# A change to a kernel

A Trainium2 kernel in Tile. Each change is traced through the code before it is run; then its result is given, and at the end why.

## The inputs

From the reference program:

~~~python
D_MODEL = 1024
BATCH = 1
SEQ = 1024
DEPTH = 1
MEM_LEN = 256
EXPAND = 2
D_MIX = EXPAND * D_MODEL
GLA_HEADS = 4
GLA_HEAD_K = 128
GLA_HEAD_V = 256
GLA_KEY_WIDTH = GLA_HEADS * GLA_HEAD_K
GLA_VAL_WIDTH = GLA_HEADS * GLA_HEAD_V
GLA_LOWRANK = 16
GLA_GATE_TAU = 16.0
HGRN_HEADS = 4
HGRN_HEAD_DIM = 128
HGRN_WIDTH = HGRN_HEADS * HGRN_HEAD_DIM
LB_FLOOR = 1e-30
XATTN_HEADS = 4
XATTN_HEAD_DIM = 128
XATTN_WIDTH = XATTN_HEADS * XATTN_HEAD_DIM
SPLIT_SIZES = (GLA_KEY_WIDTH, GLA_KEY_WIDTH, GLA_VAL_WIDTH, GLA_LOWRANK,
               HGRN_WIDTH, HGRN_WIDTH, HGRN_WIDTH,
               XATTN_WIDTH,
               D_MIX)
D_IN_PROJ = 6160
CHUNK = 16
NORM_EPS = 1e-6
PLE_DIM = 256
CHUNK_2 = 128
A_GROUPS = 8
A_GROUP_DIM = D_MODEL // A_GROUPS
A_WIDTH = A_GROUPS * A_GROUP_DIM
B_HEADS = 8
B_QK_DIM = 64
B_V_DIM = 2 * B_QK_DIM
B_QK_WIDTH = B_HEADS * 2 * B_QK_DIM
B_WIDTH = B_HEADS * B_V_DIM
Q_BLOCK = 128
ROPE_THETA = 10000.0
LN_EPS = 1e-5
RMS_EPS = 1e-5
def setup_inputs(seed=0):
    out = dict(first_inputs(seed))
    for name, value in second_inputs(seed + 1).items():
        if name != "x":
            out[name + "_2"] = value
    return out
def setup_inputs(seed=0):
    import zlib
    import numpy as np
    out = dict(_drawn_inputs(seed))
    spreads = {}
    factors = {'gla_b_gate': 3.449,
     'a_ln_g_2': 35.718,
     'a_ln_b_2': 64.0,
     'a_b_s_2': 8.0,
     'b_lam_q1_2': 3.693,
     'b_lam_k1_2': 8.0,
     'b_lam_q2_2': 64.0,
     'b_lam_k2_2': 64.0,
     'b_subln_g_2': 8.0}
    for name, (base, spread) in spreads.items():
        noise = np.random.default_rng([zlib.crc32(name.encode()), seed]).standard_normal(out[name].shape)
        drawn = base * np.exp(spread * noise) if base else spread * noise
        out[name] = __import__('jax').numpy.asarray(drawn.astype(out[name].dtype))
    for name, factor in factors.items():
        out[name] = (out[name] * factor).astype(out[name].dtype)
    return out
~~~

## The kernel

This version passes the check below. Parts that the changes do not touch are left out, as marked.

~~~python
import math
from contextlib import ExitStack, contextmanager
import numpy as np
import concourse.bass as bass
import concourse.tile as tile
from concourse import mybir
from concourse.masks import make_identity
from concourse._compat import with_exitstack
F32 = mybir.dt.float32
F32R = mybir.dt.float32r
I32 = mybir.dt.int32
U8 = mybir.dt.uint8
AF = mybir.ActivationFunctionType
ALU = mybir.AluOpType
AX = mybir.AxisListType
PSUM = bass.MemoryType.PSUM
P = 128
D = 1024
S = 1024
KT = D // P
NT = S // P
HALF = 512
EPS1 = 1e-6
ALPHA = 2.0 ** 0.25
def _fm(w, c0):
    k = w.shape[0] // P
    return w[:, c0:c0 + P].reshape(k, P, P).transpose(1, 0, 2).reshape(P, k * P)
def _tm(w, c0, half):
    x = w[half * 512:(half + 1) * 512, c0:c0 + 256]
    return x.reshape(4, P, 256).transpose(1, 0, 2).reshape(P, 1024)
def _rm(w, k):
    return w[k * P:(k + 1) * P, :]
GQ, GK, GV, GLR, HQ, HF, HI, XQ, GATE = 0, 512, 1024, 2048, 2064, 2576, 3088, 3600, 4112
UNITS = [("x", h) for h in range(4)] + [("g", h) for h in range(4)] + [("h", h) for h in range(4)]
# ... lines 35 to 40 left out
    def proj(u):
        kind, h = u
        if kind == "x":
            return [_fm(w_in, XQ + h * P)]
        if kind == "g":
            return [_fm(w_in, GQ + h * P), _fm(w_in, GK + h * P),
                    _tm(w_in, GV + h * 256, 0), _tm(w_in, GV + h * 256, 1)]
        r = [_fm(w_in, HF + h * P), _fm(w_in, HQ + h * P)]
        if h % 2 == 0:
            r += [_tm(w_in, HI + h * P, 0), _tm(w_in, HI + h * P, 1)]
        return r
    def mixed(u):
        kind, h = u
        return {"x": (1536 + h * P, 1), "g": (h * 256, 2), "h": (1024 + h * P, 1)}[kind]
    def gates(u):
        c0, n = mixed(u)
        return [_fm(w_in, GATE + c0 + f * P) for f in range(n)]
    def wout(u):
        c0, n = mixed(u)
        return [_rm(w_out, c0 // P + f) for f in range(n)]
# ... lines 61 to 73 left out
def level_masks():
    j = np.arange(P)[:, None]
    m = np.zeros((P, 8, 64), bool)
    for l in range(7):
        half = 1 << l
        i = np.arange(64)
        pos = (i // half) * 2 * half + half + i % half
        m[:, l] = ((j // (2 * half)) == (pos // (2 * half))[None]) & ((j % (2 * half)) < half)
        if l == 0:
            m[:, 0] |= (j == pos[None])
    m[:, 7] = j == (2 * np.arange(64))[None]
    return m.reshape(P, 512).astype(np.float32)
def columns(v):
    return np.ascontiguousarray(np.asarray(v).reshape(-1, P).T)
class Ctx:
    pass
def mm3(nc, ps, terms):
    n, done = len(terms), []
    for i, (lh, ll, rh, rl) in enumerate(terms):
        done.append(nc.tensor.matmul(ps, lhsT=lh, rhs=rh, start=i == 0, stop=False))
        done.append(nc.tensor.matmul(ps, lhsT=lh, rhs=rl, start=False, stop=False))
        done.append(nc.tensor.matmul(ps, lhsT=ll, rhs=rh, start=False, stop=i == n - 1))
    return done
def f32(ap):
    return ap.bitcast(F32)
def split(nc, h, l, x, eng=None):
    nc.scalar.activation(h, x, AF.Copy)
    (eng or nc.gpsimd).tensor_tensor(l, x, f32(h), ALU.subtract)
def weight_piece(c, src, dst=None, eng=None):
    raw = c.raw.tile([P, 1024], F32, name="wraw", tag="wraw")
    c.nc.sync.dma_start(raw, src)
    if dst is None:
        dst = (c.wp.tile([P, 1024], F32R, name="wh", tag="wh", bufs=3), c.wp.tile([P, 1024], F32R, name="wl", tag="wl", bufs=3))
    split(c.nc, *dst, raw, eng)
    return dst
@with_exitstack
def first_block(ctx, tc, c, ins, y, q_dram):
    nc = tc.nc
    hpool = ctx.enter_context(tc.tile_pool(name="h", bufs=1))
    c.ps1 = ctx.enter_context(tc.tile_pool(name="ps1", bufs=3, space=PSUM))
    c.ps2 = ctx.enter_context(tc.tile_pool(name="ps2", bufs=3, space=PSUM))
    c.raw = ctx.enter_context(tc.tile_pool(name="raw1", bufs=2))
    c.masks = hpool.tile([P, 512], U8, name="masks")
    wp = c.wp
    wst = ins["ws1"]
    c.wi = 0
    def piece(dst=None, eng=None):
        c.wi += 1
        return weight_piece(c, wst[c.wi - 1], dst, eng)
    def fm(ps, w, xh, xl, n=KT):
        h, l = w
        mm3(nc, ps, [(h[:, k * P:(k + 1) * P], l[:, k * P:(k + 1) * P], xh[k], xl[k]) for k in range(n)])
    def tm(ps, w2, xh, xl, t):
        terms = []
        for k in range(KT):
            h, l = w2[k // 4]
            kk = k % 4
            terms.append((xh[k][:, t * P:(t + 1) * P], xl[k][:, t * P:(t + 1) * P],
                          h[:, kk * 256:(kk + 1) * 256], l[:, kk * 256:(kk + 1) * 256]))
        mm3(nc, ps, terms)
    hxH = [c.hx.tile([P, KT, HALF], F32R, name=f"hH{s}", tag=f"H{s}") for s in range(2)]
    hxL = [c.hx.tile([P, KT, HALF], F32R, name=f"hL{s}", tag=f"L{s}") for s in range(2)]
# ... lines 136 to 138 left out
    def evac_hl(dh, dl, ps, scale_ap):
        nc.scalar.activation(dh, ps, AF.Copy, scale=scale_ap)
        nc.vector.scalar_tensor_tensor(dl, ps, scale_ap, f32(dh), op0=ALU.mult, op1=ALU.subtract)
    HH = [[hH[k][s] for k in range(KT)] for s in range(2)]
    HL = [[hL[k][s] for k in range(KT)] for s in range(2)]
    cur = Ctx()
    late = []
    NTMP = 5
    def tmp(tag, n=HALF, bufs=2, dt=F32):
        return cur.pool.tile([P, n], dt, name=tag, tag=tag, bufs=bufs)
    def T(n=HALF):
        return tmp("t", HALF, NTMP)[:, :n]
    def U():
        return tmp("u", HALF, 3)
    def a_tile():
        return c.ps1.tile([P, 512], F32, name="mm", tag="a")
    def b_tile(name):
        return c.ps2.tile([P, 512], F32, name=name, tag="b")
    def project(dst_fn):
        w = piece()
        for s in range(2):
            ps = a_tile()
            fm(ps, w, HH[s], HL[s])
            dst_fn(s, ps)
    def project_tm(dst_fn):
        w2 = (piece(), piece())
        for t2 in range(4):
            ps = a_tile()
            for i in range(2):
                t = 2 * t2 + i
                s, tt = t // 4, t % 4
                tm(ps[:, i * 256:(i + 1) * 256], w2, HH[s], HL[s], tt)
            dst_fn(t2, ps)
    def soft_parts(ps, bias):
        ab = U()
        if bias is None:
            nc.scalar.activation(ab, ps, AF.Abs)
        else:
            nc.scalar.activation(ab, ps, AF.Abs, bias=bias)
        nc.scalar.activation(ab, ab, AF.Exp, scale=-1.0)
        nc.scalar.activation(ab, ab, AF.Ln, bias=1.0)
        return ab
    def gates(nf, place=0):
        gT = []
        for f in range(nf):
            g2 = [tmp(f"gt{f + place}{s}", bufs=1) for s in range(2)]
            def dst(s, ps):
                ab = soft_parts(ps, None)
                nc.vector.scalar_tensor_tensor(ab, ps, 0.0, ab, op0=ALU.min, op1=ALU.subtract)
                nc.scalar.activation(ab, ab, AF.Exp)
                nc.vector.tensor_tensor(g2[s], ps, ab, ALU.mult)
            project(dst)
            gT.append(g2)
        return gT
    def finish(un, s, ons, o_src, wcol):
        for on, (ap, r) in zip(ons, o_src):
            nc.scalar.activation(on, ap, AF.Copy, scale=r)
        def rest():
            for f, g in enumerate(un.g):
                pt = b_tile("tr")
                for ch, on in enumerate(ons):
                    nc.tensor.transpose(pt[:, ch * P:(ch + 1) * P], on[:, f * P:(f + 1) * P], c.ident)
                nc.vector.scalar_tensor_tensor(g[s], pt, c.vec[:, wcol + f:wcol + f + 1], g[s], op0=ALU.mult, op1=ALU.mult)
        late.append(rest)
# ... lines 203 to 221 left out
    def square_sums(ot, ss):
        ons = []
        for ch in range(4):
            on = tmp("on", 256, 4)[:, :ot[ch].shape[-1]]
            nc.scalar.activation(on, ot[ch], AF.Square, accum_out=ss[:, ch:ch + 1])
            ons.append(on)
        return ons
    def new_o():
        return c.ps2.tile([P, 512], F32, name="o", tag="o", bufs=2)
    def new_v():
        return [cur.pool.tile([P, 4, 256], F32, name="v", tag="v", bufs=3) for s in range(2)]
    def project_v(v):
        project_tm(lambda t2, ps: nc.scalar.activation(
            v[t2 // 2][:, 2 * (t2 % 2):2 * (t2 % 2) + 2, :], ps.rearrange("p (t e) -> p t e", t=2), AF.Copy))
    qsc = 128.0 ** -0.5
    class Xattn:
        nf = 1
        def __init__(self, h):
            self.h = h
        def proj(self):
            self.q = [tmp("q", bufs=3) for s in range(2)]
            project(lambda s, ps: nc.scalar.activation(self.q[s], ps, AF.Copy))
        def mix(self, s, hook):
# ... lines 245 to 249 left out
            for c2 in range(2):
                sc = c.ps2.tile([P, 512], F32, name="sc", tag="b")
# ... lines 252 to 265 left out
                pt = c.ps2.tile([P, 512], F32, name="tr", tag="b")
# ... lines 267 to 282 left out
    def scan_half(s, qT, kT, bT, gs, v, dv, S_sb, o_tiles, hook):
        at = AT[c.at_i % 2]
        c.at_i += 1
        at4 = at.rearrange("p (c i) -> p c i", c=4)
        def half_views(t, m):
            v5 = t.rearrange("p (n t m) -> p n t m", t=2, m=m)
            return v5[:, :, 0, :], v5[:, :, 1, :]
        def flat(ap):
            return ap.rearrange("p a b -> p (a b)")
        def prep(l):
            if l == 7:
                return kT, half_views(qT, 1)[0]
            X = T()
            if l == 1:
                Y = T()
# ... lines 298 to 369 left out
        nc.scalar.activation(kd, kd, AF.Exp, scale=gs)
# ... lines 371 to 373 left out
        nc.scalar.activation(qI, bT, AF.Exp, scale=gs)
# ... lines 375 to 378 left out
        pt = b_tile("tr")
# ... lines 380 to 397 left out
    def running(dst, src):
        for ch in range(4):
            sl = slice(ch * P, (ch + 1) * P)
            nc.vector.tensor_tensor_scan(dst[:, sl], cur.ones, src[:, sl], 0.0, ALU.mult, ALU.add)
    class Gla:
        nf = 2
        def __init__(self, h):
            self.h = h
        def proj(self):
# ... lines 407 to 414 left out
            for s in range(2):
# ... lines 416 to 418 left out
                z = U()
                nc.vector.tensor_scalar(z, ps, bias, 0.0, op0=ALU.add, op1=ALU.min)
                nc.gpsimd.tensor_tensor(z, z, ln1, ALU.subtract)
                running(self.b[s], z)
            project(lambda s, ps: nc.scalar.activation(self.q[s], ps, AF.Copy, scale=qsc))
            project(lambda s, ps: nc.vector.tensor_copy(self.k[s], ps))
            project_v(self.v)
            self.S = tmp("S", 256, 1)
        def mix(self, s, hook):
            o2 = [new_o(), new_o()]
            ot = [o2[ch // 2][:, (ch % 2) * 256:(ch % 2) * 256 + 256] for ch in range(4)]
            scan_half(s, self.q[s], self.k[s], self.b[s], 1.0 / 16.0, self.v[s], 256, self.S, ot, hook)
            ss = tmp("ssu", 4)
            ons = square_sums(ot, ss)
            r = rstd_of(cur.pool, ss, 4, 1.0 / 256, EPS1, "g")
            finish(self, s, ons, [(ot[ch], r[:, ch:ch + 1]) for ch in range(4)], c.o_gnw)
    class Hgrn:
        nf = 1
        def __init__(self, h, even=None):
            self.h, self.even = h, even
        def proj(self):
# ... lines 440 to 445 left out
            def fgate(s, ps):
                ln1 = soft_parts(ps, None)
                zp = U()
                nc.vector.scalar_tensor_tensor(zp, ps, 0.0, ln1, op0=ALU.max, op1=ALU.add)
                nc.scalar.activation(self.k[s], zp, AF.Exp, scale=-1.0, bias=b0)
                lo = ln1
                nc.vector.scalar_tensor_tensor(lo, ps, 0.0, ln1, op0=ALU.min, op1=ALU.subtract)
                hi = U()
                nc.vector.tensor_scalar(hi, lo, b0, a0, op0=ALU.add, op1=ALU.max)
                nc.vector.tensor_scalar(lo, lo, b0, a0, op0=ALU.add, op1=ALU.min)
                nc.gpsimd.tensor_tensor(lo, lo, hi, ALU.subtract)
                nc.scalar.activation(lo, lo, AF.Exp)
# ... lines 458 to 460 left out
            project(fgate)
            project(lambda s, ps: nc.scalar.activation(self.q[s], ps, AF.Copy))
            if self.even is None:
                self.v = new_v()
                project_v(self.v)
            else:
                self.v = self.even.v
            self.S = tmp("S", 256, 1)
        def mix(self, s, hook):
            o2 = new_o()
            ot = [o2[:, ch * P:(ch + 1) * P] for ch in range(4)]
            f0 = (self.h % 2) * P
            scan_half(s, self.q[s], self.k[s], self.b[s], 1.0, self.v[s][:, :, f0:f0 + P], 128, self.S, ot, hook)
            ss = tmp("ssu", 4)
            ons = square_sums(ot, ss)
            r = rstd_of(cur.pool, ss, 4, 1.0 / 128, EPS1, "g")
            finish(self, s, ons, [(ot[ch], r[:, ch:ch + 1]) for ch in range(4)], c.o_hnw)
    def lowrank():
        G = cur.G = cur.pool.tile([P, S], F32R, name="G")
        WU = cur.WU = cur.pool.tile([P, 512], F32R, name="WU")
        nc.vector.memset(f32(G), 0.0)
        nc.vector.memset(f32(WU), 0.0)
        wl = T(P)
        nc.sync.dma_start(wl, ins["w_glr"])
        wlh = tmp("t", HALF, NTMP, F32R)[:, :P]
        wll = tmp("t", HALF, NTMP, F32R)[:, :P]
        nc.vector.tensor_copy(wlh, wl)
        nc.vector.tensor_tensor(wll, wl, f32(wlh), ALU.subtract)
        wu = T()[:16]
        nc.sync.dma_start(wu, ins["w_up"])
        nc.vector.tensor_copy(WU[0:16], wu)
        nc.vector.tensor_copy(WU[32:48], wu)
# ... lines 493 to 501 left out
    def norm_rows(src, dst, name):
        ss = tmp("ssn", 2, 3)
        for i in range(2):
            nc.scalar.activation(dst[i], src[:, i * HALF:(i + 1) * HALF], AF.Square, accum_out=ss[:, i:i + 1])
        nc.vector.tensor_tensor(ss[:, 0:1], ss[:, 0:1], ss[:, 1:2], ALU.add)
        r = rstd_of(cur.pool, ss[:, 0:1], 1, 1.0 / D, EPS1, name)
        for i in range(2):
            nc.vector.tensor_scalar(dst[i], src[:, i * HALF:(i + 1) * HALF], r[:, 0:1], None, op0=ALU.mult)
    def transposed(rows, k, dh, dl, w):
        n = len(rows) * P
        ps = c.ps2.tile([P, 512], F32, name="tr", tag="b")
        for t, r in enumerate(rows):
            j = k % 4
            nc.tensor.transpose(ps[:, t * P:(t + 1) * P], r[k // 4][:, j * P:(j + 1) * P], c.ident)
        evac_hl(dh, dl, ps[:, :n], w)
    def prologue():
        mt = [cur.pool.tile([P, D], F32, name="v", tag="v", bufs=3) for t in range(2)]
        for t in range(2):
            nc.sync.dma_start(mt[t], ins["mem"][t * P:(t + 1) * P])
        for t in range(NT):
            (nc.sync if t < 2 else nc.gpsimd).dma_start(y[t], ins["x"][t * P:(t + 1) * P])
        mh = [tmp("t", HALF, NTMP, F32R) if k < NTMP else tmp("u", HALF, 3, F32R) for k in range(KT)]
        mH = [m[:, :256] for m in mh]
        mL = [m[:, 256:] for m in mh]
        rows = []
        for t in range(2):
            r = [tmp("b", bufs=3), tmp("gt0%d" % t, bufs=1)]
            norm_rows(mt[t], r, "m")
            rows.append(r)
        for k in range(KT):
            transposed(rows, k, mH[k], mL[k], c.vec[:, c.o_mnw + k:c.o_mnw + k + 1])
        c.mkT = cur.pool.tile([P, 4, 256], F32, name="v", tag="v", bufs=3)
        c.mv = cur.pool.tile([P, 2, 512], F32, name="v", tag="v", bufs=3)
        for s in range(2):
            rows = []
            for t in range(4 * s, 4 * s + 4):
                r = [tmp("q", bufs=3), tmp("k", bufs=3)] if t % 2 == 0 else [tmp("b", bufs=3), tmp("gt1%d" % (t // 2 % 2), bufs=1)]
                norm_rows(y[t], r, "x")
                rows.append(r)
            for k in range(KT):
                transposed(rows, k, hH[k][s], hL[k][s], c.vec[:, c.o_nw + k:c.o_nw + k + 1])
        for h in range(4):
            ps = a_tile()
            fm(ps[:, :256], piece(), mH, mL)
            nc.vector.tensor_copy(c.mkT[:, h], ps[:, :256])
        for g in range(2):
            w2 = (piece(), piece())
            ps = a_tile()
            for t in range(2):
                tm(ps[:, t * 256:(t + 1) * 256], w2, mH, mL, t)
            nc.vector.tensor_copy(c.mv[:, :, g * 256:(g + 1) * 256], ps.rearrange("p (t e) -> p t e", t=2))
    ug = tc.tile_pool(name="ug", bufs=1)
    cur.pool = ug.__enter__()
    nc.scalar.preload_act_table_set("natural_log_exp_and_others")
    cur.ones = cur.pool.tile([P, P], F32, name="ones")
    nc.gpsimd.memset(cur.ones, 1.0)
    AT = [cur.pool.tile([P, HALF], F32, name=f"AT{i}") for i in range(2)]
# ... lines 559 to 566 left out
    lbt = cur.pool.tile([P, 20], F32, name="lbt")
# ... lines 568 to 574 left out
    nc.vector.tensor_scalar(A0, lb, 1e-30, None, op0=ALU.max)
    nc.scalar.activation(A0, A0, AF.Ln, scale=float(2.0 ** 50))
    nc.vector.tensor_scalar(A0, A0, -50.0 * math.log(2.0), None, op0=ALU.add)
    nc.scalar.activation(B0, lb, AF.Ln, bias=1.0, scale=-1.0)
    units = []
    for kind, h in UNITS:
        units.append(Xattn(h) if kind == "x" else Gla(h) if kind == "g" else Hgrn(h, units[-1] if h % 2 else None))
    units[0].proj()
    STEP = 10000
    base = tc.cur_priority
    last = units[-1]
    for i, un in enumerate(units):
        base += STEP
        @contextmanager
        def beside(offset=STEP // 2):
            tc.cur_priority, p0 = base + offset, tc.cur_priority
            yield
            tc.cur_priority = p0
        def first():
            if late:
                late.pop()()
            with beside():
                if i:
                    outproj(units[i - 1].g)
                if un is not last:
                    un.g = gates(un.nf)
        def second():
            late.pop()()
        tc.cur_priority = base
        if un is not last:
            un.mix(0, first)
            un.mix(1, second)
            tc.cur_priority = base + STEP * 3 // 4
            units[i + 1].proj()
            if units[i + 1] is last:
                last.g = gates(last.nf, 1)
    XH = [None, None]
    XL = [None, None]
# ... lines 613 to 615 left out
    def ple_weights():
        PW = [c.hx.tile([P, 4, 1024], F32R, name="PW", tag=tag) for tag in ("H1", "L1")]
        for k in range(4):
            piece((PW[0][:, k], PW[1][:, k]), nc.vector if k == 1 else nc.gpsimd)
        return PW
    def ple_products(PW, tiles, acc):
        for t in tiles:
            js = slice(t * P, (t + 1) * P)
            qt = cur.pool.tile([P, D], F32, name="v", tag="v", bufs=3)
            for n in range(2):
                cs = slice(n * HALF, (n + 1) * HALF)
                ps = acc()
                mm3(nc, ps, [(PW[0][:, k, js], PW[1][:, k, js], PW[0][:, 2 + k, cs], PW[1][:, 2 + k, cs]) for k in range(2)])
                nc.scalar.activation(qt[:, cs], ps, AF.Copy, scale=0.5 / ALPHA)
            nc.sync.dma_start(q_dram[js], qt)
    def final_norm(t):
        ss = tmp("ssf", 2)
        yh = [y[t][:, i * HALF:(i + 1) * HALF] for i in range(2)]
        for i in range(2):
            nc.scalar.activation(tmp("q", bufs=3), yh[i], AF.Square, accum_out=ss[:, i:i + 1])
        nc.vector.tensor_tensor(ss[:, 0:1], ss[:, 0:1], ss[:, 1:2], ALU.add)
        r = rstd_of(cur.pool, ss[:, 0:1], 1, 1.0 / D, EPS1, "f")
        for i in range(2):
            nc.vector.scalar_tensor_tensor(yh[i], yh[i], r[:, 0:1], fw[i], op0=ALU.mult, op1=ALU.mult)
    def x1_half(s):
        for t in range(4 * s, 4 * s + 4):
            final_norm(t)
        XH[s] = c.hx.tile([P, KT, HALF], F32R, name=f"XH{s}", tag=f"H{s}")
        XL[s] = c.hx.tile([P, KT, HALF], F32R, name=f"XL{s}", tag=f"L{s}")
        for t in range(4 * s, 4 * s + 4):
            j = (t % 4) * P
            for kk in range(2):
                ps = a_tile()
                for i in range(4):
                    k = 4 * kk + i
                    nc.tensor.transpose(ps[:, i * P:(i + 1) * P], y[t][:, k * P:(k + 1) * P], c.ident)
                dh = XH[s][:, 4 * kk:4 * kk + 4, j:j + P]
                dl = XL[s][:, 4 * kk:4 * kk + 4, j:j + P]
# ... lines 654 to 656 left out
    def ple_gate(g, t2, w2):
        s = t2 // 2
        ps = a_tile()
        for i in range(2):
            tm(ps[:, i * 256:(i + 1) * 256], w2, [XH[s][:, k] for k in range(KT)], [XL[s][:, k] for k in range(KT)], 2 * (t2 % 2) + i)
        cs = slice(256 * g, 256 * (g + 1))
        sg = U()
        def rest(src):
            q = T()
            nc.scalar.dma_start(q.rearrange("p (t e) -> p t e", t=2),
                                q_dram[2 * t2 * P:(2 * t2 + 2) * P, cs].rearrange("(t p) e -> p t e", p=P))
            nc.scalar.activation(sg, src, AF.Tanh, scale=0.5)
            nc.vector.scalar_tensor_tensor(sg, sg, 1.0, q, op0=ALU.add, op1=ALU.mult)
            for i in range(2):
                yc = y[2 * t2 + i][:, cs]
                nc.vector.tensor_tensor(yc, yc, sg[:, i * 256:(i + 1) * 256], ALU.add)
        if g or s:
            rest(ps)
            return None
        nc.scalar.activation(sg, ps, AF.Copy)
        return lambda: rest(sg)
    early = []
    wg = []
    NP = 4
    def first():
        late.pop()()
        with beside():
            outproj(units[-2].g)
            wg.append(ple_weights())
            ple_products(wg[0], range(NP), a_tile)
    def second():
        late.pop()()
        with beside():
            wg.extend(outproj(last.g, (0,)))
            x1_half(0)
            w0 = (piece(), piece())
            early.extend(ple_gate(0, t2, w0) for t2 in range(2))
            wg.append(w0)
    tc.cur_priority = base
    last.mix(0, first)
    last.mix(1, second)
    with beside(STEP // 2 + 500):
        ple_products(wg[0], range(NP, NT), new_o)
    late.pop()()
    outproj(last.g, (1,), wg[1:2])
    x1_half(1)
    for e in early:
        e()
    for g in range(4):
        w2 = (piece(), piece()) if g else wg[2]
        for t2 in range(0 if g else 2, 4):
            ple_gate(g, t2, w2)
    for t in range(NT):
        nc.sync.dma_start(c.z_dram[t * P:(t + 1) * P], y[t])
    ug.__exit__(None, None, None)
    return XH, XL
BF16 = mybir.dt.bfloat16
EPS2 = 1e-5
LAM0 = 0.8 - 0.6 * math.exp(-0.3 * 0)
UA, VA, ZA, QH, KH, VH, ZB, GA, GB = (1024 * i for i in range(9))
def ahead(first, second, n=8):
    first(0)
    for i in range(n):
        if i + 1 < n:
            first(i + 1)
        second(i)
def order_b(gate, product):
    for e in range(8):
        product(e)
        if 2 <= e < 6:
            gate(e + 2)
def beside(h):
    if h < 0:
        return [("v", 0), ("k", 0), ("q", 0)]
    if h == 6:
        return [("z", 6), ("k", 7), ("q", 7), ("g", 0)]
    if h == 7:
        return [("z", 7), ("g", 1), ("g", 2), ("g", 3)]
    return [("k", h + 1), ("v", h + 1), ("q", h + 1)] if h % 2 else [("z", h), ("k", h + 1), ("z", h + 1), ("q", h + 1)]
def pace(tc, h, steps, dense):
    if not steps:
        return
    order = [0]
    for b in range(7):
        order += [2 * b + 2, 2 * b + 1]
    order.append(15)
    n = len(dense)
    info = mybir.DependencyInfo(mybir.DependencyClass.NoSync, mybir.DependencyReason.DATA)
    last = -1
    for j, m in enumerate(dense):
        k = PACE(h, j, n) if PACE else -1
        if k > last and k < 16:
            tc.add_manual_dep(m.ins, steps[order[k]].ins.name, info, reason="pace")
            last = k
def PACE(h, j, n):
    return min(15, int(19 * j / n) - 1) if h == 7 else int(16 * j / n) - 1 if h == 6 else -1
def stream2(w_in, w_a, w_b, w_out):
    out = []
    def tm(w, c0):
        out.extend([_tm(w, c0, 0), _tm(w, c0, 1)])
    def fm(w, c0):
        return lambda i: out.append(_fm(w, c0 + i * P))
    for h0 in range(-1, 8):
        for what, h in beside(h0):
            if what == "v":
                tm(w_in, VH + h * P)
            else:
                out.append(_fm(w_in, {"k": KH, "q": QH, "z": ZB, "g": GB}[what] + h * P))
    order_b(fm(w_in, GB), fm(w_b, 0))
    for g in range(4):
        tm(w_in, VA + 256 * g)
    ahead(fm(w_in, UA), fm(w_in, ZA))
    ahead(fm(w_in, GA), fm(w_a, 0))
    for n in range(2):
        for k2 in range(4):
            x = w_out[k2 * 256:(k2 + 1) * 256, n * HALF:(n + 1) * HALF]
            out.append(x.reshape(2, P, HALF).transpose(1, 0, 2).reshape(P, 1024))
    return np.stack(out)
def second_block(tc, c, ins, y, XH, XL, out):
    nc = tc.nc
    c.log = []
    wst = ins["ws2"]
    wi = [0]
    stack = ExitStack()
    def pool(name, **kw):
        return tc.tile_pool(name=name, bufs=1, reuse_waits="tile", **kw)
    ps1 = stack.enter_context(pool("psa", space=PSUM))
    def pt(tag, bufs, n=HALF):
        return ps1.tile([P, n], F32, name=tag, tag=tag, bufs=bufs)
    def acc():
        return pt("a", 2)
    def tr():
        return pt("b", 1)
    def piece(dst=None):
        wi[0] += 1
        return weight_piece(c, wst[wi[0] - 1], dst)
    def fm(ps, w, xh, xl):
        h, l = w
        c.log += mm3(nc, ps, [(h[:, k * P:(k + 1) * P], l[:, k * P:(k + 1) * P], xh[k], xl[k]) for k in range(KT)])
    def tm(ps, w2, xh, xl):
        c.log += mm3(nc, ps, [(xh[k], xl[k], w2[k // 4][0][:, (k % 4) * 256:(k % 4 + 1) * 256],
                      w2[k // 4][1][:, (k % 4) * 256:(k % 4 + 1) * 256]) for k in range(KT)])
    def big(name, tag, shape=(KT, HALF)):
        return c.hx.tile([P, *shape], F32R, name=name, tag=tag)
    half = [slice(s * HALF, (s + 1) * HALF) for s in range(2)]
    s_dram = nc.dram_tensor("s_scratch", (D, S), F32, kind="Internal").ap()
    c.raw = stack.enter_context(pool("raw2"))
    tt = stack.enter_context(pool("tt"))
    rope = stack.enter_context(pool("rope"))
    def T(dt=F32):
        return tt.tile([P, HALF], dt, name="t", tag="t", bufs=5)
    def xs(s):
        return [XH[s][:, k] for k in range(KT)], [XL[s][:, k] for k in range(KT)]
    def xt(t):
        s, j = t // 4, (t % 4) * P
        return [XH[s][:, k, j:j + P] for k in range(KT)], [XL[s][:, k, j:j + P] for k in range(KT)]
    def project(dst):
        w = piece()
        for s in range(2):
            ps = acc()
            fm(ps, w, *xs(s))
            dst(s, ps)
    def project_tm(dst):
        w2 = (piece(), piece())
        for t2 in range(4):
            ps = acc()
            for i in range(2):
                tm(ps[:, i * 256:(i + 1) * 256], w2, *xt(2 * t2 + i))
            dst(t2, ps)
    R = list(y)
    def pair(name):
        return [rope.tile([P, HALF], F32, name=name, tag="sg", bufs=4) for s in range(2)]
    Ct, St = pair("Ct"), pair("St")
    invf = c.vec[:, c.o_invf:c.o_invf + 1]
    sgn = c.vec[:, c.o_sgn:c.o_sgn + 1]
    MAGIC = 1.5 * 2.0 ** 23
    C1 = 6.28125
    pi2 = 2 * math.pi
    c2 = float(np.floor((pi2 - C1) * 2 ** 22) / 2 ** 22)
    c3 = pi2 - C1 - c2
    for s in range(2):
        pi_ = T(I32)
        nc.sync.dma_start(pi_, ins["pos"][half[s]].partition_broadcast(P))
        ang = T()
        nc.vector.tensor_copy(ang, pi_)
        nc.vector.tensor_scalar(ang, ang, invf, None, op0=ALU.mult)
        n = T()
        nc.vector.tensor_scalar(n, ang, 1.0 / pi2, MAGIC, op0=ALU.mult, op1=ALU.add)
        nc.vector.tensor_scalar(n, n, MAGIC, None, op0=ALU.subtract)
        for cc in (C1, c2, c3):
            nc.vector.scalar_tensor_tensor(ang, n, -cc, ang, op0=ALU.mult, op1=ALU.add)
        nc.vector.tensor_scalar(ang, ang, 3.1415925, -3.1415925, op0=ALU.min, op1=ALU.max)
        nc.scalar.activation(n, ang, AF.Abs)
        nc.vector.tensor_scalar(n, n, -1.0, math.pi / 2, op0=ALU.mult, op1=ALU.add)
        nc.scalar.activation(Ct[s], n, AF.Sin)
        nc.scalar.activation(St[s], ang, AF.Sin)
        nc.vector.tensor_scalar(St[s], St[s], sgn, None, op0=ALU.mult)
    sg = {}
    def gate(e, early=False):
        sg[e] = [T(), T()] if early else pair("sg")
        project(lambda s, ps: nc.scalar.activation(sg[e][s], ps, AF.Tanh, scale=0.5))
    with pool("att") as ap:
        def tmp(tag, n=HALF, bufs=2, dt=F32):
            return ap.tile([P, n], dt, name=tag, tag=tag, bufs=bufs)
        def rotated(s, ps, scale):
            kr = T()
            nc.scalar.activation(kr, ps, AF.Copy, scale=scale)
            ks = T()
            for q in range(4):
                nc.sync.dma_start(ks[32 * (q ^ 1):32 * (q ^ 1) + 32], kr[32 * q:32 * q + 32])
            nc.gpsimd.tensor_tensor(kr, kr, Ct[s], ALU.mult)
            nc.gpsimd.tensor_tensor(ks, ks, St[s], ALU.mult)
            nc.vector.tensor_tensor(kr, kr, ks, ALU.add)
            return kr
        def rows(m):
            return slice(64 * m, 64 * m + 64), slice(64 - 64 * m, 128 - 64 * m)
        K, Q, V = {}, {}, {}
        def kproj(h):
            K[h] = [tmp(f"K{m}", S, 2, F32R) for m in range(2)]
            def dst(s, ps):
                kr = rotated(s, ps, 1.0)
                for m in range(2):
                    own, oth = rows(m)
                    nc.scalar.activation(K[h][m][own, half[s]], kr[own], AF.Copy)
                    nc.vector.tensor_tensor(K[h][m][oth, half[s]], kr[own], f32(K[h][m][own, half[s]]), ALU.subtract)
            project(dst)
        def qproj(h):
            Q[h] = [[[tmp(f"Q{m}{s}{p}", HALF, 1, F32R) for p in range(2)] for s in range(2)] for m in range(2)]
            def dst(s, ps):
                kr = rotated(s, ps, 0.125)
                for m in range(2):
                    own, oth = rows(m)
                    qh, ql = Q[h][m][s]
                    nc.scalar.activation(qh[own], kr[own], AF.Copy)
                    nc.vector.tensor_tensor(ql[own], kr[own], f32(qh[own]), ALU.subtract)
                    nc.sync.dma_start(f32(qh[oth]), f32(qh[own]))
                    nc.sync.dma_start(f32(ql[oth]), f32(ql[own]))
            project(dst)
        def vproj(h):
            v = [ap.tile([P, 4, 256], F32, name="v", tag=f"v{i}") for i in ((2,) if h % 4 else (0, 1))]
            if h % 4:
                v.append(y[7].rearrange("p (t e) -> p t e", t=4))
            V[h] = V[h + 1] = v
            project_tm(lambda t2, ps: nc.scalar.activation(
                v[t2 // 2][:, 2 * (t2 % 2):2 * (t2 % 2) + 2, :], ps.rearrange("p (t e) -> p t e", t=2), AF.Copy))
        def zproj(h):
            if h == 7:
                R[7] = tmp("K0", S, 2)
            def dst(s, ps):
                rs = R[h][:, half[s]]
                nc.scalar.activation(rs, ps, AF.Tanh, scale=0.5)
                nc.vector.scalar_tensor_tensor(rs, rs, 1.0, ps, op0=ALU.add, op1=ALU.mult)
            project(dst)
        late = []
        LATE = 2
        def attend(h):
            steps = []
            f0 = (h % 2) * P
            for s in range(2):
                o4 = pt("o", 1)
                st = tmp("st", 20)
                sm, ss, s2, r = [st[:, 0:4], st[:, 4:8]], st[:, 8:12], st[:, 12:16], st[:, 16:20]
                for ii in range(4):
                    i = 4 * s + ii
                    n = (i + 1) * P
                    pr = [tmp("P0", 1024, 2), tmp("P1", 1024, 1)]
                    small = tmp("small", 4)
                    for m in range(2):
                        sc = pt("s", 2, 1024)
                        for c0 in range(0, n, HALF):
                            w = max(min(HALF, n - c0), 256)
                            last = c0 + HALF >= n
                            qh, ql = (q[:, ii * P:(ii + 1) * P] for q in Q[h][m][s])
                            o_ = sc[:, c0:c0 + w]
                            nc.tensor.matmul(o_, lhsT=qh, rhs=K[h][m][:, c0:c0 + w], start=True, stop=False)
                            nc.tensor.matmul(o_, lhsT=ql, rhs=K[h][m][:, c0:c0 + w], start=False, stop=not last)
                            if last:
                                sc_last = nc.tensor.matmul(sc[:, i * P:n], lhsT=idb, rhs=mneg, start=False, stop=True)
                        mx = small[:, m:m + 1]
                        nc.vector.tensor_reduce(mx, sc[:, :n], AX.X, ALU.max, negate=True)
                        nc.scalar.activation(pr[m][:, :n], sc[:, :n], AF.Exp, bias=mx, accum_out=sm[m][:, ii:ii + 1])
                    steps.append(sc_last)
                    rr = small[:, 2:4]
                    nc.vector.reciprocal(rr[:, 0:1], sm[1][:, ii:ii + 1])
                    nc.vector.scalar_tensor_tensor(rr[:, 1:2], sm[0][:, ii:ii + 1], nlam, rr[:, 0:1], op0=ALU.mult, op1=ALU.mult)
                    nc.vector.scalar_tensor_tensor(pr[0][:, :n], pr[1][:, :n], rr[:, 1:2], pr[0][:, :n], op0=ALU.mult, op1=ALU.add)
                    for j0 in range(0, i + 1, 4):
                        aT = ap.tile([P, 4, P], F32, name="aT", tag="aT", bufs=3)
                        nj = min(4, i + 1 - j0)
                        tp = tr()
                        for j in range(nj):
                            nc.tensor.transpose(tp[:, j * P:(j + 1) * P], pr[0][:, (j0 + j) * P:(j0 + j + 1) * P], c.ident)
                        nc.scalar.activation(aT[:, :nj], tp[:, :nj * P].rearrange("p (j q) -> p j q", q=P), AF.Copy)
                        for j in range(nj):
                            pv_last = nc.tensor.matmul(o4[:, ii * P:(ii + 1) * P], lhsT=aT[:, j], rhs=V[h][j0 // 4][:, j, f0:f0 + P],
                                             start=j0 + j == 0, stop=j0 + j == i)
                    steps.append(pv_last)
                    if late and ii == LATE:
                        late.pop()()
                ob = ap.tile([P, 4, P], F32, name="ob", tag="ob", bufs=1)
                nc.scalar.activation(ob, o4.rearrange("p (t e) -> p t e", t=4), AF.Copy)
                for ii in range(4):
                    jk = tmp("jk", P, 1, BF16)
                    nc.scalar.activation(jk, ob[:, ii], AF.Square, accum_out=ss[:, ii:ii + 1])
                nc.vector.scalar_tensor_tensor(s2, sm[0], EPS2, sm[0], op0=ALU.mult, op1=ALU.mult)
                nc.vector.scalar_tensor_tensor(s2, ss, 1.0 / P, s2, op0=ALU.mult, op1=ALU.add)
                nc.gpsimd.tensor_tensor(r, s2, c.mhalf[:, :4], ALU.pow)
                nc.vector.tensor_tensor(ob, ob, r.unsqueeze(2).broadcast_to([P, 4, P]), ALU.mult)
                def gate_o(s=s, ob=ob):
                    tp = tr()
                    for ii in range(4):
                        nc.tensor.transpose(tp[:, ii * P:(ii + 1) * P], ob[:, ii], c.ident)
                    rs = R[h][:, half[s]]
                    nc.vector.scalar_tensor_tensor(y[7][:, half[s]] if h == 7 and s else rs, tp, gsub[:, 0:1], rs,
                                                   op0=ALU.mult, op1=ALU.mult)
                late.append(gate_o)
            return steps
        def constants():
            lv = T()[:, :256]
            nc.sync.dma_start(lv, ins["lamv"].partition_broadcast(P))
            lam = ap.tile([P, 4], F32, name="lam")
            nc.vector.tensor_tensor(lv[:, 0:128], lv[:, 0:128], lv[:, 128:256], ALU.mult)
            nc.vector.tensor_reduce(lam[:, 0:2], lv[:, 0:128].rearrange("p (a b) -> p a b", a=2), AX.X, ALU.add)
            nc.scalar.activation(lam[:, 0:2], lam[:, 0:2], AF.Exp)
            nc.vector.tensor_tensor(lam[:, 2:3], lam[:, 0:1], lam[:, 1:2], ALU.subtract)
            nc.vector.tensor_scalar(lam[:, 3:4], lam[:, 2:3], LAM0, -1.0, op0=ALU.add, op1=ALU.mult)
            nlam = lam[:, 3:4]
            gsub = ap.tile([P, 1], F32, name="gsub")
            nc.vector.tensor_scalar(gsub, c.vec[:, c.o_sub:c.o_sub + 1], 0.5 * (1.0 - LAM0), None, op0=ALU.mult)
            mneg = ap.tile([P, P], BF16, name="mneg")
            nc.gpsimd.memset(mneg, 0.0)
            nc.gpsimd.affine_select(out=mneg, in_=mneg, pattern=[[-1, P]], compare_op=ALU.is_ge, fill=-1e30, base=0, channel_multiplier=1)
            idb = ap.tile([P, P], BF16, name="idb")
            nc.vector.tensor_copy(idb, c.ident)
            return nlam, gsub, mneg, idb
        for h in range(-1, 8):
            if h == 0:
                nlam, gsub, mneg, idb = constants()
            todo = beside(h)
            if ("z", h) in todo:
                p0 = tc.cur_priority
                tc.cur_priority += 2000
                zproj(h)
                tc.cur_priority = p0
                todo = todo[1:]
            steps = attend(h) if h >= 0 else []
            c.log = []
            for what, h2 in todo:
                {"k": kproj, "q": qproj, "v": vproj, "z": zproj, "g": lambda e: gate(e, e < 2)}[what](h2)
            pace(tc, h, steps, c.log)
        late.pop()()
        nc.gpsimd.tensor_copy(y[7][:, half[0]], R[7][:, half[0]])
    R = y
    def gated(e, YH, YL, done):
        w = piece()
        for s in range(2):
            ps = acc()
            fm(ps, w, [m[:, half[s]] for m in YH], [m[:, half[s]] for m in YL])
            g = sg[e][s]
            nc.vector.scalar_tensor_tensor(g, g, 1.0, ps, op0=ALU.add, op1=ALU.mult)
            done(e, s, g)
        del sg[e]
    bp = stack.enter_context(pool("branches"))
    def Y(i, dt=F32R):
        return bp.tile([P, S], dt, name=f"Y{i}", tag=f"Y{i}")
    def tmp(tag, n=HALF, bufs=2, dt=F32):
        return bp.tile([P, n], dt, name=tag, tag=tag, bufs=bufs)
    place = (0, 1, 4, 6, 8, 3, 5, 7, 9, 10, 11, 12, 13, 14, 15, 2)
    Ys = [Y(i) for i in range(2 * KT)]
    YH = [Ys[place[2 * k]] for k in range(KT)]
    YL = [Ys[place[2 * k + 1]] for k in range(KT)]
    turn = [0]
    def split_half(h, l, x):
        turn[0] += 1
        nc.scalar.activation(h, x, AF.Copy)
        eng = nc.gpsimd if turn[0] % 3 == 0 else nc.vector
        eng.tensor_tensor(l, x, f32(h), ALU.subtract)
    for s in range(2):
        for k in range(KT):
            split_half(YH[k][:, half[s]], YL[k][:, half[s]], R[k][:, half[s]])
    order_b(gate, lambda e: gated(e, YH, YL, lambda e, s, g: nc.sync.dma_start(s_dram[e * P:(e + 1) * P, half[s]], g)))
    SA = y
    def spatial():
        wsT = Y(15, F32).rearrange("p (g t) -> p g t", g=8)
        nc.scalar.dma_start(wsT, ins["wsT"].rearrange("s (g t) -> s g t", g=8))
        nc.gpsimd.affine_select(out=wsT, in_=wsT, pattern=[[0, 8], [1, P]], compare_op=ALU.is_ge, fill=0.0, base=0, channel_multiplier=-1)
        bias = Y(14, F32).rearrange("p (g t) -> p g t", g=8)
        nc.scalar.dma_start(bias, ins["abs"].partition_broadcast(P).rearrange("p (g t) -> p g t", g=8))
        nc.vector.tensor_scalar(bias, bias, 0.5, None, op0=ALU.mult)
        alg = tmp("alg", 8, 1)
        nc.vector.tensor_scalar(alg, c.vec[:, c.o_alg:c.o_alg + 8], 0.5, None, op0=ALU.mult)
        halves = T()[:, :P]
        nc.vector.memset(halves, 0.5)
        for g4 in range(2):
            ps = acc()
            nc.tensor.matmul(ps, lhsT=halves, rhs=wsT[:, 4 * g4:4 * g4 + 4, :], start=True, stop=True)
            for g in range(4 * g4, 4 * g4 + 4):
                nc.vector.scalar_tensor_tensor(bias[:, g], ps[:, (g % 4) * P:(g % 4 + 1) * P], c.vec[:, c.o_alb + g:c.o_alb + g + 1],
                                               bias[:, g], op0=ALU.mult, op1=ALU.add)
        return wsT, bias, alg
    st6 = [tmp(f"st6{n}", 12, 1) for n in range(NT)]
    def stats(n, i):
        nc.vector.bn_stats(st6[n][:, 6 * i:6 * i + 6], SA[n][:, half[i]])
    def sgu(n):
        va = SA[n]
        mv = tmp("mv", 3)
        nc.vector.bn_aggr(mv[:, :2], st6[n])
        rs = c.rstd_of(bp, mv[:, 1:2], 1, 1.0, EPS2, "v")
        nc.vector.scalar_tensor_tensor(mv[:, 2:3], mv[:, 0:1], -1.0, rs, op0=ALU.mult, op1=ALU.mult)
        for i in range(2):
            nc.scalar.activation(va[:, half[i]], va[:, half[i]], AF.Identity, scale=rs[:, 0:1], bias=mv[:, 2:3])
        ps = pt("s", 2, 1024)
        for g in range(8):
            nc.tensor.matmul(ps[:, g * P:(g + 1) * P], lhsT=va[:, g * P:(g + 1) * P], rhs=wsT[:, g], start=True, stop=True)
        for g in range(8):
            nc.vector.scalar_tensor_tensor(va[:, g * P:(g + 1) * P], ps[:, g * P:(g + 1) * P],
                                           alg[:, g:g + 1], bias[:, g], op0=ALU.mult, op1=ALU.add)
    for g in range(4):
        def vdst(t2, ps):
            for i in range(2):
                n = 2 * t2 + i
                nc.scalar.activation(SA[n][:, 256 * g:256 * (g + 1)], ps[:, i * 256:(i + 1) * 256], AF.Gelu)
                if g % 2:
                    stats(n, g // 2)
                if g == 3:
                    sgu(n)
# ... lines 1083 to 1085 left out
    YH = [Y(k) for k in range(KT)]
    YL = [Y(8 + k) for k in range(KT)]
    ug = {}
    def uproj(g):
        ug[g] = [T(), T()]
        project(lambda s, ps: nc.scalar.activation(ug[g][s], ps, AF.Gelu))
    def zproj(g):
        def dst(s, ps):
            u = ug[g][s]
            for n in range(4):
                ns = slice(n * P, (n + 1) * P)
                nc.vector.tensor_tensor(u[:, ns], u[:, ns], SA[4 * s + n][:, g * P:(g + 1) * P], ALU.mult)
            zg = T()
            nc.scalar.activation(zg, ps, AF.Tanh, scale=0.5)
            nc.vector.scalar_tensor_tensor(zg, zg, 1.0, ps, op0=ALU.add, op1=ALU.mult)
            nc.vector.tensor_tensor(zg, zg, u, ALU.mult)
            split(nc, YH[g][:, half[s]], YL[g][:, half[s]], zg)
        project(dst)
        del ug[g]
    ahead(uproj, zproj)
    def gate_a(e):
        nc.scalar.dma_start(R[e], s_dram[e * P:(e + 1) * P])
        gate(e)
    ahead(gate_a, lambda e: gated(e, YH, YL, lambda e, s, g: nc.gpsimd.tensor_tensor(R[e][:, half[s]], g, R[e][:, half[s]], ALU.add)))
    MH = [big(f"MH{s}", f"H{s}") for s in range(2)]
    ML = [big(f"ML{s}", f"L{s}") for s in range(2)]
    for s in range(2):
        for k in range(KT):
            split_half(MH[s][:, k], ML[s][:, k], R[k][:, half[s]])
    def two(w):
        return [tuple(x[:, half[i]] for x in w) for i in range(2)]
    WO = [[], []]
    raw = [T(), T()]
    for i in range(2):
        nc.sync.dma_start(raw[i], wst[wi[0]][:, half[i]])
    wi[0] += 1
    for i in range(2):
        WO[0].append((T(F32R), T(F32R)))
        split(nc, *WO[0][-1], raw[i])
    for k2 in range(3):
        WO[0] += two(piece())
    for k2 in range(4):
        WO[1] += two(piece((Y(k2), Y(4 + k2))))
    z = [Y(8 + t, F32) for t in range(NT)]
    for t in range(NT):
        nc.scalar.dma_start(z[t], c.z_dram[t * P:(t + 1) * P])
    lg, lb = pair("lg"), pair("lb")
    for i in range(2):
        nc.scalar.dma_start(lg[i], ins["ln_g"][half[i]].partition_broadcast(P))
        nc.scalar.dma_start(lb[i], ins["ln_b"][half[i]].partition_broadcast(P))
    for n in range(2):
        for t in range(NT):
            s, j = t // 4, (t % 4) * P
            ps = acc()
            mm3(nc, ps, [(MH[s][:, k, j:j + P], ML[s][:, k, j:j + P], *WO[n][k]) for k in range(KT)])
            zs = z[t][:, half[n]]
            nc.vector.scalar_tensor_tensor(zs, ps, 0.5 / ALPHA, zs, op0=ALU.mult, op1=ALU.add)
            if n == 0:
                st6[t] = tmp(f"st6{t}", 12, 1)
            nc.vector.bn_stats(st6[t][:, 6 * n:6 * n + 6], zs)
            if n == 1:
# ... lines 1147 to 1150 left out
                for i in range(2):
                    zi = z[t][:, half[i]]
                    nc.scalar.activation(zi, zi, AF.Identity, scale=rs[:, 0:1], bias=mv[:, 2:3])
                    nc.vector.tensor_tensor(zi, zi, lg[i], ALU.mult)
                    (nc.vector if t == NT - 1 else nc.gpsimd).tensor_tensor(zi, zi, lb[i], ALU.add)
                    nc.sync.dma_start(out[t * P:(t + 1) * P, half[i]], zi)
    stack.close()
def rstd_of(c, pool, ss, n, scale, eps, name):
    nc = c.nc
    ms = pool.tile([P, n], F32, name=f"ms{name}", tag="ms", bufs=2)
    nc.vector.tensor_scalar(ms, ss, scale, eps, op0=ALU.mult, op1=ALU.add)
    r = pool.tile([P, n], F32, name=f"rs{name}", tag="rs", bufs=3)
    nc.gpsimd.tensor_tensor(r, ms, c.mhalf[:, :n], ALU.pow)
    return r
@with_exitstack
def kernel_body(ctx, tc, ins, offsets, out):
# ... lines 1167 to 1169 left out
    c.nc = nc
    c.rstd_of = lambda *a: rstd_of(c, *a)
    cp = ctx.enter_context(tc.tile_pool(name="const", bufs=1))
    c.wp = ctx.enter_context(tc.tile_pool(name="weights", bufs=1))
    c.hx = ctx.enter_context(tc.tile_pool(name="hx", bufs=1))
    c.ident = cp.tile([P, P], F32, name="ident")
    make_identity(nc, c.ident)
    c.mhalf = cp.tile([P, 8], F32, name="mhalf")
    nc.vector.memset(c.mhalf, -0.5)
    c.vec = cp.tile([P, ins["vec"].shape[1]], F32, name="vec")
    nc.gpsimd.dma_start(c.vec, ins["vec"])
    y = [cp.tile([P, D], F32, name=f"y{t}") for t in range(NT)]
    q_dram = nc.dram_tensor("q_scratch", (S, D), F32, kind="Internal").ap()
    c.z_dram = nc.dram_tensor("z_scratch", (S, D), F32, kind="Internal").ap()
    XH, XL = first_block(tc, c, ins, y, q_dram)
    second_block(tc, c, ins, y, XH, XL, out)
def _layout(inp):
    vecs, off = [], {}
    def add(key, a):
        off[key] = sum(v.shape[1] for v in vecs)
        vecs.append(a)
    for key, name in (("o_nw", "norm_w"), ("o_mnw", "mem_norm_w"), ("o_gb", "gla_b_gate"), ("o_gnw", "gla_norm_w"),
                      ("o_hlb", "hgrn_lower_bounds"), ("o_hnw", "hgrn_norm_w"), ("o_xnw", "xattn_norm_w"),
# ... lines 1193 to 1195 left out
    add("o_invf", np.tile(inv, 4)[:, None])
    add("o_sgn", np.tile(np.repeat(np.array([-1.0, 1.0], np.float32), 32), 2)[:, None])
# ... lines 1198 to 1217 left out
def kernel(**inputs):
    import concourse.bacc as _bacc
    from concourse.bass_utils import run_bass_kernel_spmd as _run
    laid, off = _layout({k: np.asarray(v) for k, v in inputs.items()})
    nc = _bacc.Bacc("TRN2", target_bir_lowering=False, num_devices=1)
    arrays, ins = {}, {}
    for name, a in laid.items():
        arrays[f"in_{name}_dram"] = a
        ins[name] = nc.dram_tensor(f"in_{name}_dram", a.shape, mybir.dt.from_np(a.dtype), kind="ExternalInput").ap()
    out = nc.dram_tensor("out_0_dram", (S, D), F32, kind="ExternalOutput").ap()
# ... lines 1228 to 1232 left out
~~~

## The check

Each version is built for the chip and then run in the instruction-level simulator with its race detector on. The run must end, and the outputs must be finite and agree with the reference within bounds. A version can fail by a data race, a semaphore race, a deadlock, NaN or inf, wrong values, a read of memory that it has not written, or a refusal by the build. The simulator fills memory that was never written with NaN and refuses most reads of bytes that still belong to an earlier tile. Tile gives a tile its slot at its first write; tiles of one tag take their slots in the order in which the code first writes them, while other ready work may be reordered; a deadlock over slots is found when the kernel is built.

## Change 1, to the kernel above

~~~diff
--- before.py
+++ after.py
@@ -723,15 +723,15 @@
 def order_b(gate, product):
     for e in range(8):
         product(e)
-        if 2 <= e < 6:
-            gate(e + 2)
+        if 2 <= e < 5:
+            gate(e + 3)
 def beside(h):
     if h < 0:
         return [("v", 0), ("k", 0), ("q", 0)]
     if h == 6:
         return [("z", 6), ("k", 7), ("q", 7), ("g", 0)]
     if h == 7:
-        return [("z", 7), ("g", 1), ("g", 2), ("g", 3)]
+        return [("z", 7), ("g", 1), ("g", 2), ("g", 3), ("g", 4)]
     return [("k", h + 1), ("v", h + 1), ("q", h + 1)] if h % 2 else [("z", h), ("k", h + 1), ("z", h + 1), ("q", h + 1)]
 def pace(tc, h, steps, dense):
     if not steps:
@@ -749,7 +749,7 @@
             tc.add_manual_dep(m.ins, steps[order[k]].ins.name, info, reason="pace")
             last = k
 def PACE(h, j, n):
-    return min(15, int(19 * j / n) - 1) if h == 7 else int(16 * j / n) - 1 if h == 6 else -1
+    return min(15, int(16 * j / n) - 1) if h == 7 else int(12 * j / n) - 1
 def stream2(w_in, w_a, w_b, w_out):
     out = []
     def tm(w, c0):
@@ -852,9 +852,17 @@
         nc.scalar.activation(St[s], ang, AF.Sin)
         nc.vector.tensor_scalar(St[s], St[s], sgn, None, op0=ALU.mult)
     sg = {}
-    def gate(e, early=False):
-        sg[e] = [T(), T()] if early else pair("sg")
+    def gate(e, tiles=None):
+        sg[e] = tiles or pair("sg")
         project(lambda s, ps: nc.scalar.activation(sg[e][s], ps, AF.Tanh, scale=0.5))
+    def beside_gate(e):
+        if e < 4:
+            gate(e, [T(), T()] if e < 2 else None)
+        else:
+            sg[e] = pt("s", 2, 1024)
+            w = piece()
+            for s in range(2):
+                fm(sg[e][:, half[s]], w, *xs(s))
     with pool("att") as ap:
         def tmp(tag, n=HALF, bufs=2, dt=F32):
             return ap.tile([P, n], dt, name=tag, tag=tag, bufs=bufs)
@@ -1002,12 +1010,12 @@
             steps = attend(h) if h >= 0 else []
             c.log = []
             for what, h2 in todo:
-                {"k": kproj, "q": qproj, "v": vproj, "z": zproj, "g": lambda e: gate(e, e < 2)}[what](h2)
+                {"k": kproj, "q": qproj, "v": vproj, "z": zproj, "g": beside_gate}[what](h2)
             pace(tc, h, steps, c.log)
         late.pop()()
         nc.gpsimd.tensor_copy(y[7][:, half[0]], R[7][:, half[0]])
     R = y
-    def gated(e, YH, YL, done):
+    def gated(e, YH, YL, done, after=None):
         w = piece()
         for s in range(2):
             ps = acc()
@@ -1016,6 +1024,8 @@
             nc.vector.scalar_tensor_tensor(g, g, 1.0, ps, op0=ALU.add, op1=ALU.mult)
             done(e, s, g)
         del sg[e]
+        if after:
+            after()
     bp = stack.enter_context(pool("branches"))
     def Y(i, dt=F32R):
         return bp.tile([P, S], dt, name=f"Y{i}", tag=f"Y{i}")
@@ -1034,7 +1044,13 @@
     for s in range(2):
         for k in range(KT):
             split_half(YH[k][:, half[s]], YL[k][:, half[s]], R[k][:, half[s]])
-    order_b(gate, lambda e: gated(e, YH, YL, lambda e, s, g: nc.sync.dma_start(s_dram[e * P:(e + 1) * P, half[s]], g)))
+    def gate_4():
+        ps = sg[4]
+        sg[4] = [T(), T()]
+        for s in range(2):
+            nc.scalar.activation(sg[4][s], ps[:, half[s]], AF.Tanh, scale=0.5)
+    order_b(gate, lambda e: gated(e, YH, YL, lambda e, s, g: nc.sync.dma_start(s_dram[e * P:(e + 1) * P, half[s]], g),
+                                  gate_4 if e == 0 else None))
     SA = y
     def spatial():
         wsT = Y(15, F32).rearrange("p (g t) -> p g t", g=8)
~~~

### Trace

1. The hunks, in order.
   - `order_b`: gates now run after products 2, 3 and 4 as `gate(e + 3)`, so gates 5, 6 and 7. Before, gates 4 to 7 ran after products 2 to 5. This also orders the `ws2` stream, and touches tags "sg", "a", "wh", "wl".
   - `beside(7)` gains `("g", 4)`: one more piece in the stream and in the kernel.
   - `PACE`: new rates; heads 0 to 5 are paced too. It touches only manual NoSync edges.
   - `gate(e, tiles=None)` and `beside_gate(e)`: gate 4 stays raw in PSUM tag "s" (`pt("s", 2, 1024)`).
   - The dispatch table uses `beside_gate`.
   - `gated` gains `after`.
   - `gate_4` does the tanh of gate 4 from PSUM into two `T()` tiles after product 0.

2. Does the weight stream still match its reader? `stream2` walks `beside(h0)`, so at h0 = 7 it appends z 7, g 1, g 2, g 3, g 4. `zproj(7)` is called first, then `todo[1:]` gives g 1 to g 4, and `beside_gate(4)` takes exactly one `piece()`. Then `order_b(fm(w_in, GB), fm(w_b, 0))` gives products 0, 1, 2, gate 5, product 3, gate 6, product 4, gate 7, products 5, 6, 7. The kernel calls the same `order_b`, one piece per call, and `gate_4` takes none. Eight gates and eight products, each once, in the same order on both sides.

3. Is the PSUM tile of gate 4 legal? `sg[4] = pt("s", 2, 1024)` is [128, 1024] fp32, 4 KiB per partition, two banks. `fm(sg[4][:, half[s]], ...)` writes 512 columns, one bank, per group, with `start` on its first matmul. The Trainium skill's PSUM page clears the bits of one bank per first matmul, so half 1 does not disturb half 0. The tags of `psa` are a: 2 banks, b: 1, o: 1, s: 2 x 2 = 4, in all 8 banks, as before. The tanh reads PSUM on ScalarE into SBUF, which is allowed.

4. Who else wants tag "s"? `attend(7)` comes earlier in the code, so its `sc` tiles are first written earlier. The next user is `sgu`, after `order_b`. `gate_4` reads `sg[4]` after product 0, before any `sgu`. The second slot stays free in the meantime. No cycle from this tag.

5. Do the new pace edges make a loop? Edges hold a dense matmul of head h's block until a step of `attend(h)`. For h = 0 to 6, k is at most int(12(n-1)/n) - 1 = 10; for h = 7 at most 14 with n = 4 x 96 = 384. `zproj(h)` is logged before `c.log = []`, so it is not paced. `attend(h)` needs K, Q and V of head h from the previous trips, and R[h] from that unpaced `zproj` or an earlier one. Nothing in `attend(h)` reads this trip's dense work. For -1, `pace` returns on empty `steps`. The edges point from the attention to the projections only.

6. Tag "t" has 5 slots. Gates 0 and 1 hold 4 of them. After product 0 the two tiles of `sg[0]` are free, and `gate_4` takes two: live are sg[1] (2) and sg[4] (2), four of five. Product 0 itself needs no T tile. `gated` does `del sg[e]` before `after()`, and key 0 is not key 4, so the names are right: `sg[4]` is the T pair when product 4 runs. The `ps` in `gate_4` is saved before it is replaced.

7. Tag "sg" of the rope pool: `rope.tile(..., tag="sg", bufs=4)`, two tiles per pair, so room for two pairs. By hand:
   - Ct and St first; their last readers are the k 7 and q 7 projections in trip 6.
   - Gates 2 and 3 in trip 7 take the four slots.
   - Products 0 and 1 read T tiles and free no "sg" slot.
   - Product 2 frees the pair of gate 2; gate 5 takes it.
   - Product 3 frees the pair of gate 3; gate 6 takes it.
   - Product 4 reads `sg[4]`, which is in T tiles now, and frees no "sg" slot.
   - Gate 7 asks for a pair. The four slots hold gates 5 and 6.

   In the old code gate 4 lived in "sg", so product 4 freed a pair for gate 6, and product 5 freed one for gate 7. Here gate 7 precedes product 5 in the code. The question is whether reordering saves it.

8. Follow gate 7. `project` takes `w = piece()`, then for s = 0 `ps = acc()`, matmuls, and `nc.scalar.activation(sg[e][s], ps, AF.Tanh, scale=0.5)`, which is the first write of `sg[7][0]` and so needs an "sg" slot. The same for s = 1. The acc tag is `pt("a", 2)`: the two tiles of gate 7 fill both slots once products up to 4 have drained. Each is released only after its tanh.
   An "sg" slot is released by its last readers: for sg[5], the `scalar_tensor_tensor(g, g, 1.0, ps, ...)` of product 5 and the store to `s_dram`; for sg[6], those of product 6.
   Product 5 needs `ps = acc()` for its s = 0. That tile comes after both gate 7 tiles in tag "a", and tiles of one tag are first written in code order. So product 5's first matmul cannot pass gate 7's two tiles, and needs one of their slots.

9. Can anything break this? The ring is: tanh of gate 7, s = 0, waits on an "sg" slot; every such slot waits on product 5 or 6; product 5 waits on an "a" slot; both "a" slots wait on gate 7's tanh. Moving other ready work does not help, since the third "a" tile cannot be placed ahead of the first two, and no other reader releases sg[5] or sg[6]. Weight tags have 3 slots each and could hold both pieces, but that does not supply a PSUM slot. The ring does not depend on the schedule.

10. Remaining places: `spatial` with its `affine_select`, and `sgu`, come after `order_b` and are unchanged. The later `ahead(gate_a, ...)` keeps at most two pairs live: gate(e+1) is issued with sg[e] held, then product e frees it. That fits four slots. `gated` there passes no `after`. The left-out lines around `sgu` are not part of the ring.

11. Weighing. Stream order, PSUM banks, T slots and pace edges close. The one fault is the "sg" count in the shortened `order_b`: gate 7 needs a third pair while pairs 5 and 6 are live, and with two acc slots product 5 cannot overtake. It is certain on every schedule and is met when the slots are assigned, before any value is computed. The forecast is a deadlock over slots, reported by the build.

Verdict before the run: it deadlocks (chance of passing: 3 in 100).

### Result

The version deadlocked.

~~~text
DeadlockException: Deadlock detected!
Tile Y15_17304 (needed by I-17305, InstDMACopy from kernel.py::1057) is waiting for a slot of tag 'Y15' (without tag= or offset=, a tile's tag is its name) of pool 'branches' (bufs=1); all of that tag's slots are held by Y15_15943.
Tile Y14_17307 (needed by I-17308, InstDMACopy from kernel.py::1060) is waiting for a slot of tag 'Y14' (without tag= or offset=, a tile's tag is its name) of pool 'branches' (bufs=1); all of that tag's slots are held by Y14_15942.
Tile sg_16400 (needed by I-16433, InstActivation from kernel.py::857) is waiting for a slot of tag 'sg' (without tag= or offset=, a tile's tag is its name) of pool 'rope' (bufs=4); all of that tag's slots are held by sg_16160, sg_16161, sg_16280, sg_16281.
Tile a_16466 (needed by I-16467, InstMatmult from kernel.py::93) is waiting for a slot of tag 'a' (without tag= or offset=, a tile's tag is its name) of pool 'psa' (bufs=2); all of that tag's slots are held by a_16408, a_16434.
Tile wraw_16654 (needed by I-16655, InstDMACopy from kernel.py::104) is waiting for a slot of tag 'wraw' (without tag= or offset=, a tile's tag is its name) of pool 'raw2' (bufs=1); all of that tag's slots are held by wraw_16648.
Tile wh_16650 (needed by I-16652, InstActivation from kernel.py::100) is waiting for a slot of tag 'wh' (without tag= or offset=, a tile's tag is its name) of pool 'weights' (bufs=3); all of that tag's slots are held by wh_16462, wh_16522, wh_16582.
If the tiles on a line above must be live at the same time, raise bufs= for their tag or give some of them another tag.
  line 1244, in kernel: with tile.TileContext(nc, schedule_with_timeline_sim=True) as tc:
~~~

## Trying a fix

Steps 7 to 9 found it: sg_16400 is gate 7, its four slots held by gates 5 and 6; a_16466 is product 5, its two held by gate 7. Product 4 frees no "sg" pair, so gate 7 must follow product 5; `order_b` moves stream and kernel together.

~~~diff
--- before.py
+++ after.py
@@ -724,6 +724,6 @@
     for e in range(8):
         product(e)
-        if 2 <= e < 5:
-            gate(e + 3)
+        if e in (2, 3, 5):
+            gate(7 if e == 5 else e + 3)
 def beside(h):
     if h < 0:
~~~

Products 2, 3 and 5 each free the "sg" pair that gates 5, 6 and 7 then take, and product 5 gets its "a" tiles before gate 7. The stream still holds eight gates and eight products. The T tiles stay within five: after product 0 only gates 1 and 4 hold four. What remains is a fault the deadlock hid, perhaps in the PSUM reads of gate 4 or the left-out lines; none is visible in the printed code. Chance of passing: 91 in 100.

The patched version passed the check.

The run confirms that calling gate 7 after product 5 removes the deadlock from the build, and the version then passes in the simulator; the patched version was not run on a chip. It cures the deadlock and gives up only having gate 7 ahead of product 5. "so gate 7 must follow product 5" is too strong: two `T()` tiles for gate 7 in `order_b` would also fit beside sg[4]. The new pacing was not tested alone.

## Why change 1 failed

Each tag's slots come back only after the last use of the tile that holds them, and tiles of one tag are first written in code order, which is the stated Tile rule. Gate 7 stands before product 5, which frees its pair, and its two tiles fill both "a" slots, so product 5 cannot overtake it.

The old order was safe: with gate 4 in "sg", product 4 freed a pair for gate 6 and product 5 one for gate 7.

On a chip. The build stops while the instructions are being ordered, so no program exists and nothing reaches a chip.

The trace in hindsight. The forecast was right, by the real cause. Step 7 decided it ("Gate 7 asks for a pair. The four slots hold gates 5 and 6"), and steps 8 and 9 closed the ring through tag "a". The message confirms both holdings, and the patched version passed with only gate 7's place changed. One false number is in step 5, "n = 4 x 96 = 384". `fm` logs 8 x 3 = 24 matmuls and each gate runs two halves, so a gate logs 48 and n = 4 x 48 = 192; the maximum of 14 still holds.

To carry over. When a change moves one tile out of a shared tag or brings a producer forward, recount, product by product, which release frees the slots each later allocation needs, and whether that releasing work can get its accumulator while the earlier producer still holds them.
